# A change to a kernel

A Trainium2 kernel in raw Bass. Each change is traced through the code before it is run; then its result is given, and at the end why.

## The inputs

From the reference program:

~~~python
D_MODEL = 1024
BATCH = 1
SEQ = 128
DEPTH = 2
DEC_BATCH = 1
DEC_SEQ = 512
PAST_LEN = 128
GRID_W = 64
ROPE_BASE = 10000.0
NORM_EPS = 1e-6
NEG_INF = -1e30
QBLOCK = 128
N_BRANCH = 4
BRANCH_W = 256
RET_H = 4
RET_DK = 64
RET_DV = 64
RET_CHUNK = 128
WIN_HQ = 4
WIN_HKV = 2
WIN_HD = 64
WINDOW = 128
WIN_BLOCK = 128
DIFF_H = 4
DIFF_D = 32
DIFF_DV = 2 * DIFF_D
MLA_H = 4
MLA_NOPE = 64
MLA_ROPE = 32
MLA_V = 64
MLA_QRANK = 256
MLA_KVRANK = 128
D_FF = 2816
CONV_W = 3
IN_SPLITS = (RET_H * RET_DK, RET_H * RET_DK, RET_H * RET_DV, RET_H * RET_DV, WIN_HQ * WIN_HD, WIN_HKV * WIN_HD, WIN_HKV * WIN_HD, DIFF_H * 2 * DIFF_D, DIFF_H * 2 * DIFF_D, DIFF_H * DIFF_DV, MLA_QRANK, MLA_KVRANK, MLA_ROPE)
IN_WIDTH = sum(IN_SPLITS)
kernel_name = 'hybrid_diffusion_step'
~~~

The reference program's inputs, by name, type and shape:

~~~text
x_prompt: float32 [1, 128, 1024]
x_sample: float32 [1, 512, 1024]
state_ret: float32 [1, 2, 2, 4, 64, 64]
cache_win_k: float32 [1, 2, 128, 2, 64]
cache_win_v: float32 [1, 2, 128, 2, 64]
cache_diff_k: float32 [1, 2, 128, 4, 64]
cache_diff_v: float32 [1, 2, 128, 4, 64]
cache_mla_ckv: float32 [1, 2, 128, 128]
cache_mla_krope: float32 [1, 2, 128, 32]
c: float32 [1, 1024]
c_ctx: float32 [1024]
w_mod: float32 [2, 1024, 6144]
b_mod: float32 [2, 6144]
g_mix: float32 [2, 1024]
w_in: float32 [2, 1024, 2720]
ret_decay: float32 [2, 2, 4]
win_sink: float32 [2, 4]
diff_lambda: float32 [2, 4, 32]
g_diff: float32 [2, 64]
g_mla_q: float32 [2, 256]
w_mla_uq: float32 [2, 256, 384]
g_mla_kv: float32 [2, 128]
w_mla_ukv: float32 [2, 128, 512]
w_branch: float32 [2, 4, 256, 1024]
w_gate: float32 [2, 1024, 4096]
b_gate: float32 [2, 4096]
w_out: float32 [2, 1024, 1024]
g_ffn: float32 [2, 1024]
w_up: float32 [2, 1024, 5632]
b_up: float32 [2, 5632]
w_conv: float32 [2, 3, 5632]
b_conv: float32 [2, 5632]
w_down: float32 [2, 2816, 1024]
g_final: float32 [1024]
~~~

## The kernel

This version passes the check below. Parts that the changes do not touch are left out, as marked.

~~~python
import math
from contextlib import ExitStack
import numpy as np
import concourse.bass as bass
from concourse import mybir
F32 = mybir.dt.float32
F32R = mybir.dt.float32r
ACT = mybir.ActivationFunctionType
ALU = mybir.AluOpType
AX = mybir.AxisListType
P = 128
D = 1024
KD = D // P
DEPTH = 2
CTX = 128
LAT = 512
TOK = CTX + LAT
T = TOK // P
NL = LAT // P
HALF = TOK // 2
# ... lines 21 to 23 left out
EPS = 1e-6
NEG = -1e30
D_FF = 2816
FFT = D_FF // P
# ... lines 28 to 31 left out
BANK = 512
# ... lines 33 to 39 left out
UP_GROUPS = [(0, 8), (8, 8), (16, 6)]
ACT_SLOTS = 10
# ... lines 42 to 44 left out
    for g, (j0, nj) in enumerate(UP_GROUPS):
# ... lines 46 to 56 left out
    at, where = 0, {}
# ... lines 58 to 89 left out
MOD_ORDER = [i for p in range(4) for i in (p, p + 4)] + list(range(8, 24))
PAIR_AT = {(g, dh, kh): 4 * g + 2 * dh + kh for g in range(2) for dh in range(2) for kh in range(2)}
def weight_units(li):
    mod = iter(MOD_ORDER[8 if li else 0:])
    win = lambda g: [("in", (g, half), True, li) for half in range(2)]
# ... lines 95 to 101 left out
    units += [("uq", 0, False, li)] + gate(2, 1) + [("ukv", 0, False, li)] + mods(2) + gate(2, 2) + mods(1) + gate(2, 3)
    units += mods(2) + gate(3, 0) + mods(1) + gate(3, 1) + gate(3, 2) + gate(3, 3)
    units += [("out", (dh, kh), True, li) for dh in range(2) for kh in range(2)]
    for kind, i in MLP:
        units.append((kind, i, True, li))
        if kind == "down" and i in PAIR_AT and li + 1 < DEPTH:
            units.append(("mod", MOD_ORDER[PAIR_AT[i]], False, li + 1))
    return units
# ... lines 110 to 115 stand in the diff
CUT = 2 * P
PARTS = (slice(0, CUT), slice(CUT, TOK))
WHOLE = ((0, 0, CTX), (1, CTX, TOK))
LAYER_UNITS = [weight_units(li) for li in range(DEPTH)]
UNITS = [unit for layer in LAYER_UNITS for unit in layer]
UNIT_AT = {(li, kind, i): u for u, (kind, i, _, li) in enumerate(UNITS)}
RAW = 3
WS = 2
# ... lines 124 to 126 left out
    for kind, i, _, li in UNITS:
# ... lines 128 to 136 left out
N_SPLIT = len(SPLIT_KEYS)
# ... lines 138 to 160 left out
HEADS = [(br, t, h) for br in (1, 2, 3) for t in range(T) for h in range(4)]
# ... lines 162 to 170 left out
    n, at = br - 1, (8, 14, 18)[br - 1]
# ... lines 172 to 201 left out
    return next(i for i, step in enumerate(FILL[br]) if ("gate", 16 * (br - 1) + 4 * mp + 3) in step)
# ... lines 203 to 218 left out
def build(nc, a, outs):
# ... lines 220 to 222 left out
    with ctx:
        slab = nc.alloc_sbuf_tensor("slab", [P, (nc.sbuf_usable_end - 1344) // 4], F32)
        top = [1536]
        def at(name, shape, dtype=F32, offset=None):
            size = int(np.prod(shape[1:])) * 4
            if offset is None:
                offset = top[0]
                top[0] += (size + 31) // 32 * 32
            assert offset + size <= nc.sbuf_usable_end - 64, (name, offset + size)
            return nc.alloc_sbuf_tensor_at(name, shape, dtype, offset=offset)
        x = at("x", [P, T, D])
        acc = at("acc", [P, KD, TOK], offset=top[0] - 4 * T * D)
        H_HI = top[0]
# ... lines 236 to 263 left out
        st5 = at("st5", [P, 4, 20])
# ... lines 265 to 267 left out
        BASE = (top[0] + 511) // 512 * 512
# ... lines 269 to 314 left out
        sig = at("sig", [P, 2, TOK], offset=BASE + 57344)
        w_hi.append(at("w_hi_up", [P, 2048], F32R, offset=BASE + 40960))
        w_lo.append(at("w_lo_up", [P, 2048], F32R, offset=BASE + 49152))
        raw += [at(f"raw_early{i}", [P, 2048], offset=BASE + o) for i, o in enumerate((40960, 49152, 0, 8192))]
        o3_hi, o3_lo = at("o3_hi", [P, 2, TOK], F32R, offset=OTR), at("o3_lo", [P, 2, TOK], F32R, offset=OR)
        w3_hi, w3_lo = at("w3_hi", [P, 2, D], F32R, offset=BASE + 49152), at("w3_lo", [P, 2, D], F32R, offset=OTR + 5120)
        w2_hi = [at(f"w2_hi{i}", [P, 2, 256], F32R, offset=o) for i, o in
                 enumerate((CONST + 4 * where["mprev"][0], CONST + 4 * where["mprev"][0] + 2048, CONST + 4 * where["c16"][0], Z0))]
        o2_hi, o2_lo = at("o2_hi", [P, 2, TOK], F32R, offset=Z1 + 5120), at("o2_lo", [P, 2, TOK], F32R, offset=OTR)
        w0_hi = at("w0_hi", [P, 2, D], F32R, offset=Z1)
# ... lines 325 to 329 left out
        x_saved = nc.dram_tensor("x_saved", [P, T, D], F32).ap()
        gate_rows = nc.dram_tensor("gate_rows", [DEPTH, 2, 2, D], F32).ap()
        t1 = at("t1", [P, 2, TOK], offset=NT + 5120)
        xn0 = at("xn0", [P, T, D], offset=BASE + 20480)
        xn = at("xn", [P, 2, D], offset=BASE + 57344)
        hn = at("hn", [P, 2, D], offset=BASE + 65536)
        part_out = at("part_out", [P, 2, BANK], offset=BASE + 73728)
        part_down = at("part_down", [P, 2, BANK], offset=BASE + 51392)
        grow = at("grow", [P, 2, D], offset=BASE + 77984)
        mod_turned = at("mod_turned", [P, 4, 32], offset=OTR + 19872)
        gate_row = at("gate_row", [P, BANK], offset=BASE + 85504)
        a_hi = at("a_hi", [P, ACT_SLOTS, TOK], F32R, offset=BASE)
        a_lo = at("a_lo", [P, ACT_SLOTS, TOK], F32R, offset=BASE + 25600)
        FB = BASE + 57344
        u_pad = at("u_pad", [P, 2, 2, UB], offset=FB)
        conv = at("conv", [P, 2, PADDED], offset=FB + 10304)
        usig = at("usig", [P, PADDED], offset=FB + 15456)
# ... lines 347 to 352 stand in the diff
            return const[:, s + lo:s + (n if hi is None else hi)]
        ident = c("ident")
        ps = ctx.enter_context(nc.psum_tensor("ps", [P, 8 * BANK], F32))
        def state_of(r, n):
            return state0[:, r] if n == (0, NL - 1)[r] else states[:, r, n]
        def bank(b, lo=0, hi=BANK):
            return ps[:, b * BANK + lo:b * BANK + hi]
        def mod_col(i):
            return FILL_BANK[("mod", i)] * BANK
        def mod_t_col(i):
            return FILL_BANK[("mod_row", i)] * BANK
        def pair_col(p):
            return 7 * BANK + P * (p % 2)
        def ahead_col(n):
            return (4 if n // 2 % 2 else 6) * BANK
        def ahead_read(li, n):
            return (mod_done, counts(li)(mod_done, n // 2 + 1)) if n % 2 else (ahead_done, n // 2 + 1)
        def row_cols(t):
            return slice(t * P, t * P + P)
        def tok2(b):
            return ps[:, b * BANK:(b + 2) * BANK].rearrange("p (a n) -> p a n", a=2)[:, :, 0:HALF]
        def two(ap):
            return ap.rearrange("p (a n) -> p a n", a=2)
        BMOD, GMIX, GFFN, BGATE, BUP, BCONV, GDIFF, WCONV = 0, 48, 56, 64, 96, 140, 184, (185, 229, 273)
        class Signal:
            def __init__(self, name, per_layer=1):
                self.sem, self.per = ctx.enter_context(nc.semaphore(name)), per_layer
# ... lines 380 to 392 left out
        squared, rms_done, rstd_done, xn_done = Signal("row_squares"), Signal("row_rms"), Signal("row_rstd"), Signal("row_normed")
# ... lines 394 to 428 left out
        mix_acc, mix_h, mix_done = Signal("mixed_sum", 8), Signal("mixed_high", 8), Signal("mixed_ready", 8)
        out_mm, out_half, out_read, x_out = Signal("out_product", 2 * T), Signal("out_first_half", 2), Signal("out_gated", 2 * T), Signal("x_after_mixers", 2 * T)
        grow_t, grow_c, rows_saved, grow_in = Signal("gate_rows_turned"), Signal("gate_rows_copied"), Signal("gate_rows_saved", 16), Signal("gate_rows_loaded", 64)
        pads_done = Signal("pads_zeroed")
        up_mm, up_done = Signal("up_product", FFT), Signal("up_ready", FFT)
        cv_done, sg_done, af_done = Signal("conv_ready", FFT), Signal("mlp_sigmoid", FFT), Signal("mlp_product", FFT)
        ah_done, al_done = Signal("act_high", FFT), Signal("act_ready", FFT)
        n_down = 2 * T * len(UP_GROUPS)
# ... lines 437 to 443 stand in the diff
                assert k > 0
                return li * sig.per + k
            return now
        class Steps:
            def __init__(self):
                self.n = 0
            def __call__(self):
                self.n += 1
                return self.n
        def query(br, t, h, m):
            cols = slice(t * P, t * P + P)
            if br == 1:
                return wq_t[64 * (h % 2):64 * (h % 2) + 64, h // 2, cols]
            if br == 2:
                p0 = 64 * (h % 2) + 32 * m
                return dq_t[p0:p0 + 32, h // 2, cols]
# ... lines 460 to 555 left out
        def parts_released(s):
# ... lines 557 to 561 left out
            if kind == "down":
                g, dh, kh = i
# ... lines 564 to 584 left out
        def _(sp):
            def load_small(li):
                one = slice(li, li + 1)
                loads = [0]
                def load(dst, src):
                    loads[0] += 1
                    sp.dma_start(dst, src).then_inc(small.sem, 16)
# ... lines 592 to 605 left out
            sp.dma_start(const[:, 0:P], a["const"][:, 0:P]).then_inc(const_in.sem, 16)
            sp.dma_start(crow[0:8, :], a["c_ctx"].rearrange("(k p) -> k p", p=P)).then_inc(const_in.sem, 16)
            sp.dma_start(crow[8:16, :], a["c"].rearrange("b (k p) -> (b k) p", p=P)).then_inc(const_in.sem, 16)
            def load_start():
                sp.dma_start(x[:, 0:1, :], a["x_prompt"].rearrange("b p d -> p b d")).then_inc(start_loaded[0].sem, 16)
                for t in range(1, T):
                    sp.dma_start(x[:, t:t + 1, :], a["x_sample"][:, (t - 1) * P:t * P, :].rearrange("b p d -> p b d")).then_inc(start_loaded[t].sem, 16)
            load_start()
            for li in range(DEPTH):
                now = counts(li)
                one = slice(li, li + 1)
                for kind, i, _, wl in LAYER_UNITS[li]:
                    u = UNIT_AT[wl, kind, i]
                    if li == 0 and (kind, i) == ("gate", (0, 0)):
                        load_small(0)
                        sp.dma_start(const[:, P:n_const], a["const"][:, P:n_const]).then_inc(tables_in.sem, 16)
                    if li + 1 < DEPTH and (kind, i) == ("up", 8):
                        sp.wait_ge(up_mm.sem, now(up_mm, 2))
                        load_rows(sp, li + 1)
# ... lines 625 to 627 left out
                    if unit_before(u) is not None:
                        for sig, count in raw_released(unit_before(u)):
                            sp.wait_ge(sig.sem, count)
                    for part in range(unit_loads(u)):
                        if kind == "up":
                            sp.dma_start(dst[:, :, part * P:(part + 1) * P], src[:, :, part]).then_inc(raw_loaded[HOME[u]].sem, 16)
                        elif unit_loads(u) == 2:
                            (c0, width), d0 = LAST_COLS[part], part * LAST_COLS[0][1]
                            src = a["w_in"][wl:wl + 1, i[1] * 512:(i[1] + 1) * 512, c0:c0 + width].rearrange("l (k p) n -> p (l k) n", p=P)
                            sp.dma_start(dst[:, :, d0:d0 + width], src).then_inc(raw_loaded[HOME[u]].sem, 16)
                        else:
                            sp.dma_start(dst, src).then_inc(raw_loaded[HOME[u]].sem, 16)
# ... lines 640 to 651 stand in the diff
        def _(pool):
            for li in range(DEPTH):
                now = counts(li)
                for s in range(2 if li == 0 else 1, N_SPLIT):
                    u = split_at(li, s)
                    n = unit_cols(u) // 2 if s in (1, HALF_BY_VECTOR) else unit_cols(u)
                    pool.wait_ge(hi_done.sem, now(hi_done, s + 1))
                    for c0 in range(0, n, 512):
# ... lines 660 to 663 left out
        def _(pe):
            mm, tr = nc.tensor.matmul, nc.tensor.transpose
            pe.wait_ge(const_in.sem, 48)
            tr(bank(7, 0, 16), crow[:, :], ident[0:16, 0:16]).then_inc(cond_t.sem, 1)
            def turn_vectors(b):
                for s, (n, c0) in enumerate(((96, 0), (89, 96), (88, 185), (44, 273))):
# ... lines 670 to 673 left out
            for li in range(DEPTH):
# ... lines 675 to 680 left out
                def split_unit(kind, i, layer=li):
                    s = SPLIT_KEYS.index((kind, i))
                    for sig, count in low_ready(layer, s):
                        pe.wait_ge(sig.sem, count)
                    _, k, n = unit_shape[split_at(layer, s)]
                    return [w[part_slot(layer, s)][:, 0:k * n].rearrange("p (k n) -> p k n", k=k) for w in (w_hi, w_lo)]
# ... lines 687 to 720 left out
                def mod_ahead(n, g):
                    if n % 4 < 2:
                        pe.wait_ge(up_done.sem, now(up_done, min(FFT, sum(UP_GROUPS[g]) + AHEAD)))
                    else:
                        pe.wait_ge(down_read.sem, now(down_read, 2 * T * g + T))
                    if n % 2:
                        sig, count = ahead_read(li + 1, n - 1)
                        pe.wait_ge(sig.sem, count)
# ... lines 729 to 746 left out
                def turn_rows(layer, which, t):
                    pe.wait_ge(xn_done.sem, ROW_BASE[layer, which] + t + 1)
                    if t >= 2:
                        pe.wait_ge(t1_done.sem, TURN_BASE[layer, which] + t - 1)
                        pe.wait_ge(t1_act.sem, ROW_BASE[layer, which] - T + t - 1)
                    if which == "in" and t == 3:
                        pe.wait_ge(x_down.sem, counts(layer - 1)(x_down, n_down))
# ... lines 754 to 758 left out
                def first_product(turns):
                    n = G_COLS[0][1]
                    w_hl = [None, None]
# ... lines 762 to 778 left out
                def in_product(g, between=None, behind=()):
                    n, base = G_COLS[g][1], Z_BASE[g]
                    for half in range(2):
                        if (g, half) == (0, 0):
                            pe.wait_ge(lo_vec.sem, 1)
                            w_hl = [w[part_slot(li, 0)][:].rearrange("p (k n) -> p k n", k=4) for w in (w_hi, w_lo)]
                        else:
                            w_hl = split_unit("in", (g, half))
# ... lines 787 to 824 left out
                def ret_norm(part):
# ... lines 826 to 829 left out
                    else:
# ... lines 831 to 833 left out
                        turn_rstd(ret_rec, part - 1, 5).then_inc(rx_mm.sem, 1)
                def gate_chunk(q, ks=range(KD)):
                    n, m, half = chunk_at(q)
                    w_hl = split_unit("gate", (n, m // 2))
                    cols = slice(half * HALF, half * HALF + HALF)
# ... lines 839 to 843 left out
                def branch_chunk(q):
                    n, m, half = chunk_at(q)
                    cols = slice(half * HALF, (half + 1) * HALF)
# ... lines 847 to 854 left out
                    w_hl = [high, w3_lo[:, :, m * P:(m + 1) * P]]
# ... lines 856 to 860 left out
                def fill(item, **part):
                    for other in ahead_on_bank(item):
                        sig, count = left_bank(other)
                        pe.wait_ge(sig.sem, now(sig, count))
# ... lines 865 to 1168 left out
                def gate_tile(m):
                    w_hl = split_unit("gate", (3, m // 2))
# ... lines 1171 to 1202 left out
                def out_sweep(dh, kh, tiles):
                    w_hl = split_unit("out", (dh, kh))
# ... lines 1205 to 1227 left out
                def up_tile(j):
                    w_hl = split_unit("up", j)
                    s4 = 4 * (j % 2)
                    pe.wait_ge(up_done.sem, now(up_done, j - 1))
                    for g in range(len(UP_GROUPS) - 1):
                        for odd in range(2):
                            if j == UP_GROUPS[g + 1][0] + AHEAD + odd:
                                pe.wait_ge(down_read.sem, now(down_read, 2 * T * g + (10 if odd else 7)))
                                if odd and li + 1 < DEPTH:
                                    sig, count = ahead_read(li + 1, PAIR_AT[g, 1, 1])
                                    pe.wait_ge(sig.sem, count)
# ... lines 1239 to 1244 left out
                def first_up(j, tokens):
                    w_hl = split_unit("up", j)
                    cols = PARTS[tokens]
                    base = TURN_BASE[li, "ffn"]
                    pe.wait_ge(h_done.sem, base + (T if tokens else 2))
                    if j == 1 and tokens == 0:
                        pe.wait_ge(t1_done.sem, base + 3)
                        pe.wait_ge(t1_act.sem, ROW_BASE[li, "ffn"] - T + 3)
                    for k in range(KD):
                        for part in range(2):
                            last = product3([bank(4 * j + 2 * tokens + part, 0, cols.stop - cols.start)], w_hl, lambda w: w[:, k, part * P:(part + 1) * P],
                                            (h_hi[:, k], h_lo[:, k]), [lambda ap: ap[:, cols]], k == 0, k == KD - 1)
# ... lines 1257 to 1262 left out
                def down_sweep(g, dh, kh, tiles, ks=None):
                    j0, nj = UP_GROUPS[g]
                    nk = nj // 2
                    ks = ks or range(nk)
                    w_hl = split_unit("down", (g, dh, kh))
                    ups = min(FFT, j0 + nj + AHEAD)
                    for t in tiles:
                        b = ROW_BANK[dh][t]
                        if kh == 0 and dh == 0 and t in (0, 4):
                            pe.wait_ge(up_done.sem, now(up_done, ups if t else ups - 1))
                        if kh == 0 and dh == 1 and t < 2:
                            pe.wait_ge(down_read.sem, now(down_read, 2 * T * g + t + 1))
                        if kh == 0 and dh == 1 and t >= 3 and (g, 0, 1) in PAIR_AT and li + 1 < DEPTH:
                            sig, count = ahead_read(li + 1, PAIR_AT[g, 0, 1])
                            pe.wait_ge(sig.sem, count)
                            pe.wait_ge(mvec_done.sem, counts(li + 1)(mvec_done, 1))
                        at_ = row_cols(t)
                        for k4 in ks:
                            k = kh * nk + k4
                            if dh == 0 and t == 0:
                                pe.wait_ge(al_done.sem, now(al_done, j0 + k + 1))
                            sl = (j0 + k) % ACT_SLOTS
                            for q, (xi, wi) in enumerate(((0, 0), (0, 1), (1, 0))):
                                last = mm(bank(b), (a_hi, a_lo)[xi][:, sl, at_], w_hl[wi][:, k4, :],
                                          start=k == 0 and q == 0, stop=k == nj - 1 and q == 2)
                        if kh and nk - 1 in ks:
                            last.then_inc(down_mm.sem, 1)
                        elif kh == 0 and t == T - 1:
# ... lines 1291 to 1303 stand in the diff
                        down_sweep(g, dh, kh, range(T), range(2, 3))
                        return
                    down_sweep(g, dh, kh, range(T))
                    if (g, dh, kh) in PAIR_AT and li + 1 < DEPTH:
                        if (g, dh, kh) == (0, 0, 0):
                            pe.wait_ge(up_done.sem, now(up_done, sum(UP_GROUPS[g]) + AHEAD))
                            turn_mod_vectors()
                        mod_ahead(PAIR_AT[g, dh, kh], g)
# ... lines 1312 to 1320 left out
        def _(sc):
# ... lines 1322 to 1326 left out
            act_(stat[:, 6, 0:1], eps_c[:], ACT.Sqrt)
            for t in range(T):
                sc.wait_ge(start_loaded[t].sem, 16)
                act_(xn0[:, t, :], x[:, t, :], ACT.Square, accum_out=st5[:, 2, t:t + 1]).then_inc(squared.sem, 1)
                sc.wait_ge(squared.sem, t + 1)
                act_(st5[:, 0, t:t + 1], st5[:, 2, t:t + 1], ACT.Sqrt, bias=eps_c[:], scale=1.0 / D).then_inc(rms_done.sem, 1)
            for li in range(DEPTH):
                now = counts(li)
                one = slice(li, li + 1)
                nxt = [0]
                def round_unit():
# ... lines 1338 to 1342 left out
                    if slot_before(s) is not None:
                        sig, count = parts_released(slot_before(s))
                        sc.wait_ge(sig.sem, now(sig, count))
                    elif li:
                        sig, count = parts_released(max(q for q in range(N_SPLIT) if part_slot(li - 1, q) == part_slot(li, s)))
                        sc.wait_ge(sig.sem, counts(li - 1)(sig, count))
                    act_(w_hi[part_slot(li, s)][:, 0:n], raw[HOME[u]][:, 0:n], ACT.Copy).then_inc(hi_done.sem, 1)
                def round_quarter(q):
# ... lines 1351 to 1353 left out
                    if q == 0:
                        sc.wait_ge(raw_loaded[HOME[u]].sem, loaded_count(u))
                        if slot_before(s) is not None:
                            sig, count = parts_released(slot_before(s))
                            sc.wait_ge(sig.sem, now(sig, count))
# ... lines 1359 to 1367 left out
                def row_rms(which, t, junk):
                    n = ROW_BASE[li, which] + t + 1
                    if which == "in":
                        sc.wait_ge(x_down.sem, counts(li - 1)(x_down, n_down - T + t + 1))
                    elif which == "ffn":
                        sc.wait_ge(x_out.sem, now(x_out, T + t + 1))
                    else:
                        sc.wait_ge(x_down.sem, now(x_down, n_down - T + t + 1))
                    src = x[:, t, :] if which == "end" else x[:, t, :].rearrange("p (k n) -> p k n", k=KD)
                    act_(junk, src, ACT.Square, accum_out=st5[:, 2, t:t + 1]).then_inc(squared.sem, 1)
                    sc.wait_ge(squared.sem, n)
                    act_(st5[:, 0, t:t + 1], st5[:, 2, t:t + 1], ACT.Sqrt, bias=eps_c[:], scale=1.0 / D).then_inc(rms_done.sem, 1)
                def row_scaled(which, t):
                    sc.wait_ge(rstd_done.sem, ROW_BASE[li, which] + t + 1)
                    if t >= 2:
                        sc.wait_ge(turn_mm.sem, TURN_BASE[li, which] + t - 1)
                    act_(xn[:, t % 2, :], x[:, t, :], ACT.Identity, scale=st5[:, 1, t:t + 1]).then_inc(xn_done.sem, 1)
# ... lines 1385 to 1395 left out
                def row_high(which, t):
                    sc.wait_ge(t1_done.sem, TURN_BASE[li, which] + t + 1)
                    sc.wait_ge(t1_act.sem, ROW_BASE[li, which] - T + t + 1)
                    act_(h_hi[:, :, row_cols(t)], hn[:, t % 2, :].rearrange("p (k n) -> p k n", k=KD), ACT.Copy).then_inc(hh_done.sem, 1)
# ... lines 1400 to 1453 left out
                def take_ret_gate(t):
                    sc.wait_ge(rg_mm.sem, now(rg_mm, t + 1))
                    act_(ret_g[:, :, t * P:(t + 1) * P], bank(6, 0, BW).rearrange("p (k n) -> p k n", k=2), ACT.Tanh, scale=0.5).then_inc(rg_act.sem, 1)
                def ret_root():
                    sc.wait_ge(rv_mm.sem, now(rv_mm, 1))
                    act_(st5[:, 2, :], bank(5, 0, 4 * T), ACT.Sqrt, bias=eps_c[:], scale=1.0 / 64).then_inc(rv_act.sem, 1)
# ... lines 1460 to 1469 left out
                def take_gate(q):
                    n, m, half = chunk_at(q)
# ... lines 1472 to 1477 left out
                def attention(br):
                    head0 = 4 * T * (br - 1)
                    for i in range(STEPS):
                        if i >= LAG + 4 and (i - LAG) % 4 == 0:
                            take_heads(br, (i - LAG) // 4 - 1)
                        if i < 4 * T:
                            a_ = head0 + i
                            _, t, h = HEADS[a_]
                            nk = P * len(key_blocks(br, t))
                            for m2 in range(2 if br == 2 else 1):
# ... lines 1488 to 1491 left out
                                bias = stat[:, 1, m % 8:m % 8 + 1]
# ... lines 1493 to 1495 left out
                                act_(prob(m)[:, 0:nk], bank(score_bank(m), c0, c0 + nk), ACT.Exp, bias=bias, scale=SCALES[br],
                                     accum_out=stat[:, 2, m % 8:m % 8 + 1]).then_inc(exp_done.sem, 1)
                        if LAG <= i < 4 * T + LAG:
                            a_ = head0 + i - LAG
                            nk = P * len(key_blocks(br, HEADS[a_][1]))
# ... lines 1501 to 1546 left out
                act_(cdec[:], lgam[:, 8:12], ACT.Exp, scale=float(P)).then_inc(tab_exp.sem, 1)
# ... lines 1548 to 1607 left out
                act_(sq_q[:], z[1][:, :, 256:512], ACT.Square).then_inc(prep_act.sem, 1)
                round_unit()
                sc.wait_ge(prep_in.sem, now(prep_in, 1))
                act_(st5[:, 1, 0:T], st5[:, 0, 0:T], ACT.Sqrt, bias=eps_c[:], scale=1.0 / BW).then_inc(prep_act.sem, 1)
# ... lines 1612 to 1614 left out
                act_(sq_kv[:], z5[:, :, 0:128], ACT.Square).then_inc(prep_act.sem, 1)
                sc.wait_ge(prep_in.sem, now(prep_in, 2))
                act_(st5[:, 1, T:2 * T], st5[:, 0, T:2 * T], ACT.Sqrt, bias=eps_c[:], scale=1.0 / P).then_inc(prep_act.sem, 1)
# ... lines 1618 to 1634 left out
                def take(dst, rows_, n, src=None):
# ... lines 1636 to 1638 left out
                    act_(dst, ps[0:rows_, b * BANK:b * BANK + n] if src is None else src(b), ACT.Copy).then_inc(mla_done.sem, 1)
# ... lines 1640 to 1649 left out
                act_(st5[:, 2, :], bank(mla_bank(k), 0, 4 * T), ACT.Sqrt, bias=eps_c[:], scale=1.0 / 64).then_inc(mla_done.sem, 1)
# ... lines 1651 to 1672 left out
                def mix_high(m):
                    sc.wait_ge(mix_acc.sem, now(mix_acc, m + 1))
                    act_(mix_hi[:, m, :], acc[:, m, :], ACT.Copy, scale=0.5).then_inc(mix_h.sem, 1)
                def load_x(t):
                    sc.wait_ge(mix_done.sem, now(mix_done, -(-(t + 1) * D // TOK)))
                    sc.dma_start(x[:, t, :], x_saved[:, t, :]).then_inc(x_loaded.sem, 16)
                def load_gate(v):
                    sc.wait_ge(rows_saved.sem, now(rows_saved, 16))
                    for c_ in range(2):
                        sc.dma_start(grow[:, c_, :], gate_rows[li, v, c_:c_ + 1, :].to_broadcast([P, D])).then_inc(grow_in.sem, 16)
# ... lines 1683 to 1693 left out
                act_(gate_row[0:KD, :], ps[0:KD, 7 * BANK:8 * BANK], ACT.Copy).then_inc(grow_c.sem, 1)
# ... lines 1695 to 1718 left out
                for kind, j in MLP:
                    if kind == "up":
# ... lines 1721 to 1724 left out
                        for part in range(2):
                            bias = vcol[:, BUP + FFT * part + j:BUP + FFT * part + j + 1]
                            u = u_pad[:, j % 2, part, :]
                            edge, b0, b1 = (CUT, s4 + part, s4 + part + 2) if j < 2 else (HALF, s4 + 2 * part, s4 + 2 * part + 1)
                            for d0, b, c0, n in ((1, b0, 0, CTX), (2 + CTX, b0, CTX, edge - CTX), (2 + edge, b1, 0, TOK - edge)):
                                ins = act_(u[:, d0:d0 + n], bank(b, c0, c0 + n), ACT.Identity, bias=bias)
# ... lines 1731 to 1733 left out
                    if kind == "up":
                        sc.wait_ge(cv_done.sem, now(cv_done, j + 1))
                        if j:
                            sc.wait_ge(af_done.sem, now(af_done, j))
                        act_(usig[:], conv[:, 1, :], ACT.Sigmoid).then_inc(sg_done.sem, 1)
                        sc.wait_ge(af_done.sem, now(af_done, j + 1))
                        if j >= ACT_SLOTS:
                            before = next(g_ for g_, (a0, n_) in enumerate(UP_GROUPS) if a0 <= j - ACT_SLOTS < a0 + n_)
                            sc.wait_ge(down_mm.sem, now(down_mm, 2 * T * (before + 1)))
                        act_(a_hi[:, j % ACT_SLOTS, 0:CTX], act[:, 0:CTX], ACT.Copy)
                        act_(a_hi[:, j % ACT_SLOTS, CTX:TOK], act[:, 1 + CTX:1 + TOK], ACT.Copy).then_inc(ah_done.sem, 1)
# ... lines 1745 to 1760 stand in the diff
            V = nc.vector
            tt, ts, stt = V.tensor_tensor, V.tensor_scalar, V.scalar_tensor_tensor
            V.memset(ones[:], 1.0).then_inc(made.sem, 1)
            V.memset(eps_c[:], EPS).then_inc(made.sem, 1)
            V.memset(lam_init[:], LAM0).then_inc(made.sem, 1)
            V.memset(cond_c[:], 0.0).then_inc(made.sem, 1)
            ve.wait_ge(made.sem, 4)
            ve.wait_ge(cond_t.sem, 1)
# ... lines 1769 to 1776 left out
            def take_vectors(li):
# ... lines 1778 to 1780 left out
                ts(vcol[:, BGATE:BGATE + 32], vcol[:, BGATE:BGATE + 32], 0.5, None, ALU.mult).then_inc(vstep.sem, 1)
                ve.wait_ge(vstep.sem, step())
            def row_rstd(n, t):
                ve.wait_ge(rms_done.sem, n)
                V.reciprocal(st5[:, 1, t:t + 1], st5[:, 0, t:t + 1]).then_inc(rstd_done.sem, 1)
            for li in range(DEPTH):
# ... lines 1787 to 1798 left out
                def take_ahead(n):
                    ve.wait_ge(mvec_done.sem, li + 2)
                    ve.wait_ge(mod_mm.sem, counts(li + 1)(mod_mm, n + 1))
                    c0, i, half = ahead_col(n), MOD_ORDER[n], slice(2 * (n % 2), 2 * (n % 2) + 2)
                    V.transpose(mod_turned[:, half, :].rearrange("p b r -> p (b r)"), ps[:, c0:c0 + 64]).then_inc(vstep.sem, 1)
                    ve.wait_ge(vstep.sem, step())
                    sig, count = ahead_read(li + 1, n)
                    tt(mod[:, 2 * i:2 * i + 2, :], mod_turned[:, half, 0:2],
                       mcol[:, 2 * i:2 * i + 2].unsqueeze(2).to_broadcast([P, 2, 2]), ALU.add).then_inc(sig.sem, 1)
                    if n % 2:
                        ve.wait_ge(ahead_done.sem, n // 2 + 1)
                        ve.wait_ge(sig.sem, count)
# ... lines 1811 to 1824 left out
                def scale(i, k0, n):
# ... lines 1826 to 1893 left out
                def mixer_norm():
                    for t in range(T):
# ... lines 1896 to 1900 left out
                        ve.wait_ge(rstd_done.sem, t + 1)
                        ts(xn0[:, t, :], x[:, t, :], st5[:, 1, t:t + 1], None, ALU.mult).then_inc(xn_done.sem, 1)
# ... lines 1903 to 1933 left out
                def take_branch(q):
                    n, m, half = chunk_at(q)
# ... lines 1936 to 1938 left out
                    if n == 0:
                        stt(to, to, 1.0, bank(FILL_BANK[("branch", q)], 0, HALF), ALU.add, ALU.mult).then_inc(b_read.sem, 1)
                    else:
                        part = gprod[:, half * HALF:(half + 1) * HALF]
                        stt(part, gs[:, q % 4, :], 1.0, bank(FILL_BANK[("branch", q)], 0, HALF), ALU.add, ALU.mult).then_inc(b_read.sem, 1)
# ... lines 1944 to 1946 left out
                        tt(to, to, part, ALU.add).then_inc(acc_sum.sem, 1)
                def attention(br):
                    head0 = 4 * T * (br - 1)
                    def softmax_bias(a_, m2):
                        _, t, h = HEADS[a_]
                        nk = P * len(key_blocks(br, t))
# ... lines 1953 to 1963 left out
                        V.tensor_reduce(stat[:, 0, col], bank(b, c0, c0 + nk), AX.X, ALU.max).then_inc(vstep.sem, 1)
                        ve.wait_ge(vstep.sem, step())
                        if br == 1:
                            ts(stat[:, 0, col], stat[:, 0, col], SCALES[br], sink[:, h:h + 1], ALU.mult, ALU.max).then_inc(vstep.sem, 1)
                            ve.wait_ge(vstep.sem, step())
                            ts(stat[:, 1, col], stat[:, 0, col], -1.0, None, ALU.mult).then_inc(bias_done.sem, 1)
                        else:
                            ts(stat[:, 1, col], stat[:, 0, col], -SCALES[br], None, ALU.mult).then_inc(bias_done.sem, 1)
                    def probs_normed(a_):
                        nk = P * len(key_blocks(br, HEADS[a_][1]))
# ... lines 1974 to 1985 left out
                        if br == 2:
                            p2 = prob(m + 1)[:, 0:nk]
                            ts(p2, p2, stat[:, 4, c0 + 1:c0 + 2], lam[:], ALU.mult, ALU.mult).then_inc(vstep.sem, 1)
                            ve.wait_ge(vstep.sem, step())
                            stt(p, p, stat[:, 4, c0:c0 + 1], p2, ALU.mult, ALU.add).then_inc(norm_done.sem, 1)
                        else:
                            ts(p, p, rec, None, ALU.mult).then_inc(norm_done.sem, 1)
# ... lines 1993 to 2036 left out
                for n in (17, 15, 13, 11, 9, 7, 5, 3):
                    stt(q_, q_, 1.0 / n, s2, ALU.add, ALU.mult).then_inc(vstep.sem, 1)
                    ve.wait_ge(vstep.sem, step())
                stt(q_, q_, 1.0, s_, ALU.add, ALU.mult).then_inc(vstep.sem, 1)
                ve.wait_ge(vstep.sem, step())
                ts(s_, decay[:], 0.0, None, ALU.min).then_inc(vstep.sem, 1)
                ve.wait_ge(vstep.sem, step())
                stt(lgam[:], q_, -2.0, s_, ALU.mult, ALU.add).then_inc(tab_arg.sem, 1)
                stt(lam[:], dsum[:, 2:3], -1.0, dsum[:, 3:4], ALU.mult, ALU.add).then_inc(vstep.sem, 1)
# ... lines 2046 to 2048 left out
                ts(one_minus[:], lam_init[:], -1.0, 1.0, ALU.mult, ALU.add).then_inc(vstep.sem, 1)
                ve.wait_ge(vstep.sem, step())
                ts(vcol[:, GDIFF:GDIFF + 1], vcol[:, GDIFF:GDIFF + 1], one_minus[:], None, ALU.mult).then_inc(vstep.sem, 1)
# ... lines 2052 to 2055 left out
                stt(decay_b[:], decay_b[:], K8, c("upb").unsqueeze(1).to_broadcast([P, 4, P]), ALU.mult, ALU.mult).then_inc(vstep.sem, 1)
# ... lines 2057 to 2059 left out
                ts(kdec[:], kdec[:], K8, None, ALU.mult).then_inc(vstep.sem, 1)
                ve.wait_ge(vstep.sem, step())
                def centre(ap, n):
                    V.tensor_reduce(st5[:, 0, 0:n], ap, AX.X, ALU.add).then_inc(vstep.sem, 1)
                    ve.wait_ge(vstep.sem, step())
                    ts(st5[:, 1, 0:n], st5[:, 0, 0:n], 1.0 / 64, None, ALU.mult).then_inc(vstep.sem, 1)
                    ve.wait_ge(vstep.sem, step())
                    tt(ap, ap, st5[:, 1, 0:n].unsqueeze(2).to_broadcast([P, n, 64]), ALU.subtract).then_inc(vc_done.sem, 1)
# ... lines 2068 to 2115 left out
                def widen(rec):
                    V.reciprocal(st5[:, 3, :], st5[:, 2, :]).then_inc(vstep.sem, 1)
# ... lines 2118 to 2124 left out
                for c2 in range(2):
# ... lines 2126 to 2128 left out
                    stt(o_t[0][:, c2, :], o_t[0][:, c2, :], 0.5, ret_g[:, c2, :], ALU.mult, ALU.mult).then_inc(ret_o.sem, 1)
# ... lines 2130 to 2152 left out
                V.tensor_reduce(st5[:, 0, 0:T], sq_q[:], AX.X, ALU.add).then_inc(prep_in.sem, 1)
                low_weights(("gate", (1, 0)), 1024, 2048, li)
                ve.wait_ge(prep_act.sem, now(prep_act, 2))
                V.reciprocal(st5[:, 0, 0:T], st5[:, 1, 0:T]).then_inc(vstep.sem, 1)
                ve.wait_ge(vstep.sem, step())
                zq, zk = z[1][:, :, 256:512], z5[:, :, 0:128]
                tt(zq, zq, st5[:, 0, 0:T].unsqueeze(2).to_broadcast([P, T, BW]), ALU.mult).then_inc(vstep.sem, 1)
# ... lines 2160 to 2162 left out
                V.tensor_reduce(st5[:, 0, T:2 * T], sq_kv[:], AX.X, ALU.add).then_inc(prep_in.sem, 1)
# ... lines 2164 to 2166 left out
                V.reciprocal(st5[:, 0, T:2 * T], st5[:, 1, T:2 * T]).then_inc(vstep.sem, 1)
                ve.wait_ge(vstep.sem, step())
                tt(zk, zk, st5[:, 0, T:2 * T].unsqueeze(2).to_broadcast([P, T, P]), ALU.mult).then_inc(vstep.sem, 1)
# ... lines 2170 to 2181 left out
                for c2 in range(2):
                    ve.wait_ge(mla_done.sem, now(mla_done, 5 + T + c2 + 1))
                    stt(o_t[0][:, c2, :], o_t[0][:, c2, :], vcol[:, GDIFF:GDIFF + 1], o_rms[:, c2, :], ALU.mult, ALU.mult).then_inc(diff_o.sem, 1)
                ve.wait_ge(w2_high.sem, now(w2_high, 1))
                for i in range(4):
                    cols = slice(256 * i, 256 * i + 256)
# ... lines 2188 to 2205 left out
                for m in range(KD):
                    ve.wait_ge(gate_sig.sem, now(gate_sig, m + 1))
                    ve.wait_ge(br_mm.sem, now(br_mm, m + 1))
                    stt(two(gprod[:]), two(sig[:, m % 2, :]), 1.0, tok2(4 * (m % 2) + 2), ALU.add, ALU.mult).then_inc(gate_read.sem, 1)
# ... lines 2210 to 2212 left out
                    stt(mix_lo[:, m, :], acc[:, m, :], 0.5, mix_hi[:, m, :].bitcast(F32), ALU.mult, ALU.subtract).then_inc(mix_done.sem, 1)
                ve.wait_ge(x_loaded.sem, now(x_loaded, 16 * T))
                ve.wait_ge(grow_in.sem, now(grow_in, 32))
                def add_rows(t, dh, parts, gated, done, n):
                    cols = slice(dh * BANK, dh * BANK + BANK)
                    tt(parts[:, n % 2, :], bank(ROW_BANK[dh][t]), grow[:, min(t, 1), cols], ALU.mult).then_inc(gated.sem, 1)
                    ve.wait_ge(gated.sem, now(gated, n))
                    tt(x[:, t, cols], x[:, t, cols], parts[:, n % 2, :], ALU.add).then_inc(done.sem, 1)
# ... lines 2221 to 2232 left out
                def conv_tile(j):
                    ve.wait_ge(up_done.sem, now(up_done, j + 1))
                    for part in range(2):
                        col = lambda b0: vcol[:, b0 + FFT * part + j:b0 + FFT * part + j + 1]
                        u, cv = u_pad[:, j % 2, part, :], conv[:, part, :]
                        ts(cv, u[:, 0:PADDED], col(WCONV[0]), col(BCONV), ALU.mult, ALU.add).then_inc(vstep.sem, 1)
                        ve.wait_ge(vstep.sem, step())
                        stt(cv, u[:, 1:1 + PADDED], col(WCONV[1]), cv, ALU.mult, ALU.add).then_inc(vstep.sem, 1)
# ... lines 2241 to 2252 left out
                    sl = j % ACT_SLOTS
                    tt(a_lo[:, sl, 0:CTX], act[:, 0:CTX], a_hi[:, sl, 0:CTX].bitcast(F32), ALU.subtract)
                    tt(a_lo[:, sl, CTX:TOK], act[:, 1 + CTX:1 + TOK], a_hi[:, sl, CTX:TOK].bitcast(F32), ALU.subtract).then_inc(al_done.sem, 1)
                def take_down(g, dh, t):
                    n = 2 * T * g + T * dh + t + 1
                    ve.wait_ge(down_mm.sem, now(down_mm, n))
                    add_rows(t, dh, part_down, down_read, x_down, n)
# ... lines 2260 to 2263 left out
                for kind, i in MLP:
# ... lines 2265 to 2267 left out
                    g, dh, kh = i
                    if kh and (g, dh) != (len(UP_GROUPS) - 1, 1):
                        for t in range(T):
                            take_down(g, dh, t)
                    if li + 1 < DEPTH and i in PAIR_AT:
                        if i == (0, 0, 0):
                            take_mod_vectors()
                        take_ahead(PAIR_AT[i])
                last = lambda t: take_down(len(UP_GROUPS) - 1, 1, t)
                if li + 1 < DEPTH:
                    norm_rows(li + 1, "in", last)
                ts(lam_init[:], lam_init[:], LAM_DECAY, 0.8 * (1 - LAM_DECAY), ALU.mult, ALU.add).then_inc(vstep.sem, 1)
# ... lines 2280 to 2309 stand in the diff
        "w_conv", "b_conv", "w_down", "g_final"]
_OUTS = [(1, CTX, D), (1, LAT, D), (1, DEPTH, 2, 4, 64, 64), (1, DEPTH, CTX, 2, 64), (1, DEPTH, CTX, 2, 64),
         (1, DEPTH, CTX, 4, 64), (1, DEPTH, CTX, 4, 64), (1, DEPTH, CTX, 128), (1, DEPTH, CTX, 32)]
def kernel(**inputs):
    import concourse.bacc as bacc
    from concourse.bass_utils import run_bass_kernel_spmd
    nc = bacc.Bacc("TRN2", target_bir_lowering=False, num_devices=1, dynamic_dma_scratch_size=1024)
    arrays = {name: np.ascontiguousarray(inputs[name]) for name in _INS}
    arrays["const"] = shape_constants()
    aps = {name: nc.dram_tensor(f"in_{name}", v.shape, F32, kind="ExternalInput").ap() for name, v in arrays.items()}
    outs = [nc.dram_tensor(f"out_{i}", shape, F32, kind="ExternalOutput").ap() for i, shape in enumerate(_OUTS)]
# ... lines 2321 to 2323 left out
~~~

## The check

Each version is built for the chip and then run in the instruction-level simulator with its race detector on. The run must end, and the outputs must be finite and agree with the reference within bounds. A version can fail by a data race, a semaphore race, a deadlock, NaN or inf, wrong values, a read of memory that it has not written, or a refusal by the build. The simulator fills memory that was never written with NaN and refuses most reads of bytes that still belong to an earlier tile. The race detector takes semaphore waits and drains, with what follows from them, as order. Queue order serves between TensorE's matmuls and transposes, except in the row-tile case below; on another engine it does not order a compute instruction's write after an earlier compute instruction's read, whatever the distance. It also counts as data races, when nothing orders them, two engines on one PSUM bank and 32-partition quadrant, reads included; two matmuls from different row tiles of one tiling mode into one bank and quadrant; and two Pool instructions in which different Q7 cores both read or both write the same 16 partitions, the cores being counted from each operand's start partition. A wait on an engine's compute instruction covers its earlier compute instructions. Most reads of SBUF or PSUM bytes last written under another tensor's name are refused, padding included.

## Change 1, to the kernel above

~~~diff
--- before.py
+++ after.py
@@ -110,6 +110,7 @@
 ROW_BANK = ((0, 1, 2, 3, 4), (0, 1, 5, 6, 7))
 TURN_BANK = {"in": ((2, 3), (1, 4), (3, 5), (6, 7), (4, 5)), "ffn": ((2, 3), (0, 1), (4, 5), (2, 3), (6, 7))}
 SWEEPS = ((0, (0, 1, 2)), (1, (0, 1, 2)), (0, (3, 4)), (1, (3, 4)))
+END_SWEEPS = ((0, (0, 1, 2)), (1, (0, 1, 2)), (0, (3,)), (1, (3,)))
 FIRST_SWEEPS = ((0, (0, 1, 2)), (1, (0, 1)), (0, (3, 4)), (1, (2, 3, 4)))
 TURN_BASE = {(0, "in"): 0, (0, "ffn"): KD, (1, "in"): KD + T, (1, "ffn"): KD + 2 * T}
 ROW_BASE = {(0, "in"): 0, (0, "ffn"): T, (1, "in"): 2 * T, (1, "ffn"): 3 * T, (1, "end"): 4 * T}
@@ -347,6 +348,7 @@
         act = at("act", [P, PADDED], offset=FB + 18048)
         y_tm = at("y_tm", [P, T, D], offset=BASE + 57344)
         g_fin = at("g_fin", [P, D], offset=H_HI)
+        y_gain = at("y_gain", [P, T, BANK], offset=H_HI + 4 * D)
         crow = at("crow", [16, P], offset=BASE + 16384)
         def c(name, lo=0, hi=None):
             s, n = where[name]
@@ -437,7 +439,9 @@
         down_mm, down_half = Signal("down_product", n_down), Signal("down_first_half", 2 * len(UP_GROUPS))
         down_read, x_down = Signal("down_gated", n_down), Signal("x_after_mlp", n_down)
         gfin, y_done, y_out = (Signal(n) for n in ("g_final_loaded", "y_ready", "y_written"))
-        half_square, half_bias, end_square = Signal("last_half_squares"), Signal("last_half_bias"), Signal("last_row_squares")
+        half_square, half_bias, end_square = Signal("end_half_squares"), Signal("end_half_bias"), Signal("last_row_squares")
+        y_scaled, quarter_mm, quarter_read = Signal("y_half_scaled"), Signal("last_quarter_product"), Signal("last_quarter_read")
+        quarter_x, quarter_square, quarter_bias = Signal("last_quarter_added"), Signal("last_quarter_squares"), Signal("last_quarter_bias")
         vstep, vstart = Signal("vector_step"), Signal("vector_start")
         def counts(li):
             def now(sig, k):
@@ -640,12 +644,13 @@
             sp.wait_ge(up_mm.sem, DEPTH * up_mm.per)
             sp.dma_start(g_fin[:], a["g_final"].unsqueeze(0).to_broadcast([P, D])).then_inc(gfin.sem, 16)
             for t in range(T - 1):
+                sp.wait_ge(y_scaled.sem, t + 1)
                 sp.wait_ge(y_done.sem, t + 1)
                 dst = y_prompt.rearrange("b p d -> p b d") if t == 0 else y_sample[:, (t - 1) * P:t * P, :].rearrange("b p d -> p b d")
                 sp.dma_start(dst, y_tm[:, t:t + 1, :]).then_inc(y_out.sem, 16)
-            for half in range(2):
+            for half, (sig, count) in enumerate(((y_scaled, T), (y_done, T))):
                 cols = slice(half * BANK, half * BANK + BANK)
-                sp.wait_ge(y_done.sem, T + half)
+                sp.wait_ge(sig.sem, count)
                 sp.dma_start(y_sample[:, (NL - 1) * P:NL * P, cols].rearrange("b p d -> p b d"), y_tm[:, T - 1:T, cols]).then_inc(y_out.sem, 16)
             sp.wait_ge(y_out.sem, 16 * (T + 1))
         @block.gpsimd
@@ -1291,13 +1296,27 @@
                             last.then_inc(down_half.sem, 1)
                         if (g, dh) == (len(UP_GROUPS) - 1, 1) and li + 1 < DEPTH and (kh, t) in ((0, 3), (0, 4), (1, 4)):
                             turn_rows(li + 1, "in", {(0, 3): 0, (0, 4): 1, (1, 4): 2}[kh, t])
+                def last_quarter(quarter):
+                    j0, nj = UP_GROUPS[-1]
+                    nk = nj // 2
+                    cols = slice(quarter * 256, quarter * 256 + 256)
+                    for k in range(nj):
+                        w_hl = split_unit("down", (len(UP_GROUPS) - 1, 1, k // nk))
+                        sl = (j0 + k) % ACT_SLOTS
+                        for q, (xi, wi) in enumerate(((0, 0), (0, 1), (1, 0))):
+                            last = mm(bank(ROW_BANK[1][T - 1], cols.start, cols.stop), (a_hi, a_lo)[xi][:, sl, row_cols(T - 1)], w_hl[wi][:, k % nk, cols],
+                                      start=k == 0 and q == 0, stop=k == nj - 1 and q == 2)
+                    last.then_inc((down_mm if quarter else quarter_mm).sem, 1)
                 def turn_mod_vectors():
                     pe.wait_ge(rows_in.sem, counts(li + 1)(rows_in, 16 * N_ROWS))
                     tr(bank(7, 0, 64), rows[0:64, 0, :], ident[0:64, 0:64]).then_inc(mvec_t.sem, 1)
                 def down_tiles(g, dh, kh):
                     if (g, dh) == (len(UP_GROUPS) - 1, 1):
-                        for kh_, tiles in SWEEPS if kh else ():
+                        for kh_, tiles in (SWEEPS if li + 1 < DEPTH else END_SWEEPS) if kh else ():
                             down_sweep(g, dh, kh_, tiles)
+                        if kh and li + 1 == DEPTH:
+                            for quarter in range(2):
+                                last_quarter(quarter)
                         return
                     if (g, dh, kh) == (len(UP_GROUPS) - 1, 0, 1):
                         down_sweep(g, dh, kh, range(T), range(2))
@@ -1745,16 +1764,34 @@
                 assert nxt[0] == N_SPLIT
                 root_table()
                 sc.wait_ge(cache_out.sem, now(cache_out, 16 * 10))
-            for t in range(T - 1):
-                row_rms("end", t, y_tm[:, t, :])
-                if t == 0:
-                    sc.wait_ge(x_down.sem, now(x_down, n_down - T))
-                    act_(y_tm[:, T - 1, 0:BANK], x[:, T - 1, 0:BANK], ACT.Square, accum_out=st5[:, 3, 0:1]).then_inc(half_square.sem, 1)
+            def end_rms(t):
+                sc.wait_ge(x_down.sem, now(x_down, n_down - T + t + 1))
+                act_(y_tm[:, t, BANK:D], x[:, t, BANK:D], ACT.Square, accum_out=st5[:, 2, t:t + 1]).then_inc(squared.sem, 1)
+                sc.wait_ge(squared.sem, ROW_BASE[li, "end"] + t + 1)
+                act_(st5[:, 0, t:t + 1], st5[:, 2, t:t + 1], ACT.Sqrt, bias=st5[:, 3, 5 + t:6 + t], scale=1.0 / D).then_inc(rms_done.sem, 1)
+            def y_half(t):
+                sc.wait_ge(rstd_done.sem, ROW_BASE[li, "end"] + t + 1)
+                act_(y_tm[:, t, 0:BANK], y_gain[:, t, :], ACT.Identity, scale=st5[:, 1, t:t + 1]).then_inc(y_scaled.sem, 1)
+            sc.wait_ge(x_down.sem, now(x_down, n_down - T))
+            for t in range(T):
+                act_(y_tm[:, t, BANK:D], x[:, t, 0:BANK], ACT.Square, accum_out=st5[:, 3, t:t + 1]).then_inc(half_square.sem, 1)
+            sc.wait_ge(half_bias.sem, 1)
+            end_rms(0)
+            end_rms(1)
+            y_half(0)
+            end_rms(2)
+            y_half(1)
+            y_half(2)
+            end_rms(3)
+            sc.wait_ge(quarter_x.sem, 1)
+            act_(y_tm[:, T - 1, BANK:BANK + 256], x[:, T - 1, BANK:BANK + 256], ACT.Square, accum_out=st5[:, 3, 10:11]).then_inc(quarter_square.sem, 1)
+            y_half(3)
             sc.wait_ge(x_down.sem, now(x_down, n_down))
-            act_(y_tm[:, T - 1, BANK:D], x[:, T - 1, BANK:D], ACT.Square, accum_out=st5[:, 3, 1:2]).then_inc(end_square.sem, 1)
+            act_(y_tm[:, T - 1, BANK + 256:D], x[:, T - 1, BANK + 256:D], ACT.Square, accum_out=st5[:, 3, 11:12]).then_inc(end_square.sem, 1)
             sc.wait_ge(end_square.sem, 1)
-            sc.wait_ge(half_bias.sem, 1)
-            act_(st5[:, 0, T - 1:T], st5[:, 3, 1:2], ACT.Sqrt, bias=st5[:, 3, 2:3], scale=1.0 / D).then_inc(rms_done.sem, 1)
+            sc.wait_ge(quarter_bias.sem, 1)
+            act_(st5[:, 0, T - 1:T], st5[:, 3, 11:12], ACT.Sqrt, bias=st5[:, 3, 12:13], scale=1.0 / D).then_inc(rms_done.sem, 1)
+            y_half(T - 1)
             sc.wait_ge(cache_out.sem, DEPTH * cache_out.per)
         @block.vector
         def _(ve):
@@ -2280,30 +2317,41 @@
                 ve.wait_ge(vstep.sem, step())
             def y_rows(t):
                 ve.wait_ge(rstd_done.sem, ROW_BASE[li, "end"] + t + 1)
-                for half in range(2 if t == T - 1 else 0):
-                    cols = slice(half * BANK, half * BANK + BANK)
-                    stt(y_tm[:, t, cols], x[:, t, cols], st5[:, 1, t:t + 1], g_fin[:, cols], ALU.mult, ALU.mult).then_inc(y_done.sem, 1)
-                if t < T - 1:
-                    stt(y_tm[:, t, :], x[:, t, :], st5[:, 1, t:t + 1], g_fin[:], ALU.mult, ALU.mult).then_inc(y_done.sem, 1)
+                stt(y_tm[:, t, BANK:D], x[:, t, BANK:D], st5[:, 1, t:t + 1], g_fin[:, BANK:D], ALU.mult, ALU.mult).then_inc(y_done.sem, 1)
+            def last_quarter(quarter, produced, read, added):
+                cols, part = slice(BANK + quarter * 256, BANK + quarter * 256 + 256), part_down[:, (n_down - T + 1) % 2, quarter * 256:quarter * 256 + 256]
+                ve.wait_ge(produced[0].sem, produced[1])
+                tt(part, bank(ROW_BANK[1][T - 1], quarter * 256, quarter * 256 + 256), grow[:, 1, cols], ALU.mult).then_inc(read[0].sem, 1)
+                ve.wait_ge(read[0].sem, read[1])
+                tt(x[:, T - 1, cols], x[:, T - 1, cols], part, ALU.add).then_inc(added.sem, 1)
             end = lambda t: row_rstd(ROW_BASE[li, "end"] + t + 1, t)
             ve.wait_ge(gfin.sem, 16)
+            ve.wait_ge(x_down.sem, now(x_down, n_down - T))
+            for t in range(T):
+                tt(y_gain[:, t, :], x[:, t, 0:BANK], g_fin[:, 0:BANK], ALU.mult).then_inc(vstep.sem, 1)
+            step_gain = [step() for t in range(T)][-1]
+            ve.wait_ge(vstep.sem, step_gain)
+            ve.wait_ge(half_square.sem, T)
+            ts(st5[:, 3, 5:5 + T], st5[:, 3, 0:T], 1.0 / D, EPS, ALU.mult, ALU.add).then_inc(half_bias.sem, 1)
             last(0)
             last(1)
             end(0)
+            y_rows(0)
             last(2)
             end(1)
-            y_rows(0)
+            y_rows(1)
             end(2)
-            y_rows(1)
             y_rows(2)
-            ve.wait_ge(half_square.sem, 1)
-            ts(st5[:, 3, 2:3], st5[:, 3, 0:1], 1.0 / D, EPS, ALU.mult, ALU.add).then_inc(half_bias.sem, 1)
             last(3)
-            last(4)
+            last_quarter(0, (quarter_mm, 1), (quarter_read, 1), quarter_x)
             end(3)
             y_rows(3)
-            end(4)
-            y_rows(4)
+            last_quarter(1, (down_mm, now(down_mm, n_down)), (down_read, now(down_read, n_down)), x_down)
+            ve.wait_ge(quarter_square.sem, 1)
+            ve.wait_ge(half_bias.sem, 1)
+            stt(st5[:, 3, 12:13], st5[:, 3, 10:11], 1.0 / D, st5[:, 3, 5 + T - 1:5 + T], ALU.mult, ALU.add).then_inc(quarter_bias.sem, 1)
+            end(T - 1)
+            y_rows(T - 1)
 _INS = ["x_prompt", "x_sample", "state_ret", "cache_win_k", "cache_win_v", "cache_diff_k", "cache_diff_v", "cache_mla_ckv",
         "cache_mla_krope", "c", "c_ctx", "w_mod", "b_mod", "g_mix", "w_in", "ret_decay", "win_sink", "diff_lambda", "g_diff",
         "g_mla_q", "w_mla_uq", "g_mla_kv", "w_mla_ukv", "w_branch", "w_gate", "b_gate", "w_out", "g_ffn", "w_up", "b_up",
~~~

### Trace

1. Hunks in order.
 - `END_SWEEPS` is added: tile 4 is taken out of the last sweeps.
 - `y_gain` [128,5,512] is placed at `H_HI + 4096`, 10240 bytes.
 - Two signals are renamed. Six are added: `y_scaled`, `quarter_mm`, `quarter_read`, `quarter_x`, `quarter_square`, `quarter_bias`.
 - SP output: waits on `y_scaled` and `y_done` per row; the last row's halves wait on one signal each.
 - PE: `last_quarter` writes bank 7 in two column halves; `down_tiles` calls it in the last layer.
 - ScalarE tail: first-half squares into `st5[:,3,0:5]`, `end_rms`, `y_half`, quarter squares in columns 10 and 11.
 - VectorE tail: `y_gain`, biases in `st5[:,3,5:10]`, `last_quarter`, half-width `y_rows`.

2. Sweeps. In layer 1, group 2, dh=1, the sweeps take tiles 0,1,2 with kh=0, then kh=1, then tile 3 with kh=0, then kh=1. `down_mm` gains 4, reaching now(59), since `n_down` = 2·5·3 = 30 per layer. Corrected count: `n_down` is 30, so tiles 0 to 3 give 26, 27, 28, 29 and the second quarter gives 30. With t=4 absent, the `elif kh == 0 and t == T - 1` increment of `down_half` is missing for this unit. Does something wait for it? The users shown are through `parts_released`, whose waits guard a successor in a weight slot; these are the closing down units of the last layer. The return lines of `parts_released` are left out, but no printed wait in the tail names `down_half`.

3. PE `last_quarter` arithmetic. nj=6, nk=3, so k=0..2 uses unit (2,1,0) and k=3..5 uses (2,1,1), with `k % nk` 0..2. `sl` = (16+k)%10 = 6,7,8,9,0,1, the slots `down_sweep` uses. Each quarter has 18 matmuls, start on the first, stop on the last. Activation readiness: `al_done` was waited on by earlier dh=0 sweeps on PE. Values are those of the old tile.

4. Bank 7 as an accumulator. The first quarter fills columns 0:256 of `ROW_BANK[1][4]` = 7. The second starts with start=True in columns 256:512. Does this spoil the first? The Trainium skill's PSUM page says the first-matmul flag clears written bits over the bank, not data, and the first group is finished. Its values survive.

5. Bank 7 between engines. PE ends quarter 0 with `last.then_inc((down_mm if quarter else quarter_mm).sem, 1)` and the loop `for quarter in range(2): last_quarter(quarter)` goes directly to quarter 1. The waits ahead of its matmuls are those in `split_unit`, `for sig, count in low_ready(layer, s)`, about weights already used by quarter 0. VectorE waits `quarter_mm` >= 1, then issues `tt(part, bank(ROW_BANK[1][T - 1], quarter * 256, ...), grow...)`, reading bank 7, columns 0:256, on all 128 partitions. PE meanwhile writes bank 7, columns 256:512, on all 128 partitions.

6. Could some wait order the two? VectorE's read can precede quarter 1 only if PE waits, directly or through another engine, on `quarter_read` or a later VectorE signal. `quarter_read` has a single waiter, `ve.wait_ge(read[0].sem, read[1])`, on VectorE itself. The read can follow quarter 1 only if VectorE waits, directly or through another engine, on `down_mm` = now(30) first; that wait belongs to `last_quarter(1, ...)`, after the read. The preceding `last(3)` waits on now(29), which PE signals before quarter 0. Neither direction is ordered. The same skill page says two engines must not touch one bank and quadrant at once, disjoint columns included, and that guarding must be by bank and quadrant. The check counts exactly this as a data race. On timing, `quarter_mm` fires just as PE starts 18 more matmuls, so real overlap is expected too.

7. In the former version tile 4 had one `down_mm` increment after all its matmuls, with no later PE write to bank 7. Tiles 0 to 3 sit in banks 0, 1, 5, 6, so quarter matmuls do not touch those.

8. `part_down` slots. `last(3)` has n=29, slot 1. The quarters use (30-5+1)%2 = 0, last read by `last(2)` (n=28). The rewrite follows that read: `end(2)` waits on `rms_done`, which ScalarE raised after `x_down` >= 28. The quarters themselves take disjoint columns.

9. `y_gain`. Bytes `H_HI+4096` to `H_HI+14336`, next to `g_fin`, over the h region, whose extent lies in left-out lines. VectorE writes after `gfin`, whose DMA followed all `up_mm`. All five rows are written before `y_half`, which waits on `rstd_done`, a later VectorE event.

10. `y_tm` junk. The first squares write `y_tm[:, t, BANK:D]` over the u_pad/conv/act area. The `x_down` >= 25 wait covers VectorE's uses, and ScalarE's own `act` read is covered through `ah_done`, then the `a_lo` work, then `x_down`. `end_rms` rewrites the same halves after `half_bias`, which followed `half_square` >= 5. `y_rows` comes after `rms_done`. These are all closed.

11. Norm arithmetic. The bias is sum/D + EPS, the scale 1/D applies to the second half; row 4 adds column 10 into column 12 with column 9, then column 11 through the Sqrt. This equals the full mean square. Same-engine reads have waits on `half_bias` and `end_square`.

12. Deadlock and counts. VectorE runs last(0), last(1), end(0); ScalarE needs 26, then 27, before `y_half(0)`. `quarter_x` comes before `end(3)`, and ScalarE waits on it after `end_rms(3)`. `y_done` and `y_scaled` each reach 5, and SP issues 4+2 stores for 96 = 16·6. No cycle appears.

13. Weighing. The lasting finding is step 5: VectorE reading the first quarter of bank 7 against PE's unordered second-quarter writes there. Nothing printed makes a build refusal, NaN or hang come earlier. The forecast is a PSUM bank data race in the last tile of the last layer.

Verdict before the run: it fails with a data race (chance of passing: 4 in 100).

### Result

The version failed with a data race.

~~~text
PsumBankConflict: PSUM bank conflict (core 0): DVE READ(ps) and the earlier PE WRITE(ps) both use PSUM bank 7, partitions 0-31, and nothing orders them: the earlier instruction is PE instruction #14669 and engine DVE is only synchronized with PE instructions through #14651.
Prior Instruction I-17695 :  PE Matmult out=[dt.float32@ps_set+3840:[[4096, 128], [1, 256]]] in=[dt.float32r@w_hi1_57_set+1280:[[2048, 128], [1, 256]], dt.float32r@a_lo_183_set+1152:[[6400, 128], [1, 128]]] start_tensor_calc=False stop_tensor_calc=True tile_size=(128, 128) tile_position=(0, 0)  update:S[down_product]++1
Current Instruction I-25433 : DVE TensorTensor wait:S[last_quarter_product]>=1 out=[dt.float32@part_down_178_set:[[1024, 128], [1, 256]]] in=[dt.float32@ps_set+3584:[[4096, 128], [1, 256]], dt.float32@grow_179_set+1536:[[2048, 128], [1, 256]]] op=AluOpType.mult  update:S[last_quarter_read]++1
~~~

## Trying a fix

Steps 5 and 6 found it: quarter 1's last matmul (I-17695, PE #14669, `ps` 3840) and the DVE read at 3584 share bank 7; `quarter_mm` covers only #14651, 18 matmuls earlier. A separate, released bank for quarter 1 keeps the overlap that a wait on `quarter_read` would remove.

~~~diff
--- before.py
+++ after.py
@@ -1301,9 +1301,10 @@
                     nk = nj // 2
                     cols = slice(quarter * 256, quarter * 256 + 256)
+                    pe.wait_ge(down_read.sem, now(down_read, n_down - T))
                     for k in range(nj):
                         w_hl = split_unit("down", (len(UP_GROUPS) - 1, 1, k // nk))
                         sl = (j0 + k) % ACT_SLOTS
                         for q, (xi, wi) in enumerate(((0, 0), (0, 1), (1, 0))):
-                            last = mm(bank(ROW_BANK[1][T - 1], cols.start, cols.stop), (a_hi, a_lo)[xi][:, sl, row_cols(T - 1)], w_hl[wi][:, k % nk, cols],
+                            last = mm(bank(ROW_BANK[1 - quarter][T - 1], cols.start, cols.stop), (a_hi, a_lo)[xi][:, sl, row_cols(T - 1)], w_hl[wi][:, k % nk, cols],
                                       start=k == 0 and q == 0, stop=k == nj - 1 and q == 2)
                     last.then_inc((down_mm if quarter else quarter_mm).sem, 1)
@@ -2322,5 +2323,5 @@
                 cols, part = slice(BANK + quarter * 256, BANK + quarter * 256 + 256), part_down[:, (n_down - T + 1) % 2, quarter * 256:quarter * 256 + 256]
                 ve.wait_ge(produced[0].sem, produced[1])
-                tt(part, bank(ROW_BANK[1][T - 1], quarter * 256, quarter * 256 + 256), grow[:, 1, cols], ALU.mult).then_inc(read[0].sem, 1)
+                tt(part, bank(ROW_BANK[1 - quarter][T - 1], quarter * 256, quarter * 256 + 256), grow[:, 1, cols], ALU.mult).then_inc(read[0].sem, 1)
                 ve.wait_ge(read[0].sem, read[1])
                 tt(x[:, T - 1, cols], x[:, T - 1, cols], part, ALU.add).then_inc(added.sem, 1)
~~~

Quarter 0 stays in bank 7 and quarter 1 moves to bank 4. That bank's last reader is the first-half product of tile 4, the 25th `down_read` of the layer, which PE now waits for; its `down_mm` was raised earlier, so no cycle arises. VectorE reads the matching bank. The remaining risks are the missing last `down_half` increment and the left-out layout under `y_gain`; both look harmless. Chance of passing: 85 in 100.

The patched version passed the check.

The run confirms the forecast: the race is gone and no second fault showed; the patched version was not run on a chip. The patch cures the fault and keeps quarter 1's matmuls free of `quarter_read`. Its new `down_read` wait also stands before quarter 0, which stays in bank 7 and does not need it. The forecast's views on `down_half` and on the layout under `y_gain` rest on left-out lines.

## Why change 1 failed

The deciding rule is the check's, and the Trainium skill's PSUM page gives it too: two engines may not use one bank and quadrant at once, disjoint columns included. Before the change, tile 4's single `down_mm` increment came after all its matmuls, so the read had no later write beside it.

The fault is one that a chip can meet: that page reports `PSUM_COLLISION` and mostly wrong data in a read where the two accesses overlap, which is likely here (not run on a chip).

The trace in hindsight. The trace's forecast was right, and steps 5 and 6 decided it.

Step 2 is false in "`down_mm` gains 4, reaching now(59)": the argument is 29, and 59 is the raw semaphore value, 30+29; the same step then gives 29 itself.

Step 2 on `parts_released` and step 9 on the extent of the h region rest on left-out lines. The patched version keeps `END_SWEEPS` and `y_gain`, so its pass settles the doubts of steps 2 and 9 for the simulator.

To carry over. When one engine reads part of a PSUM bank early, while another may still write other columns of it, check that the two accesses are ordered with each other, or that they sit in different banks or different 32-partition quadrants.
